# A change to a kernel

A Trainium2 kernel in raw Bass. Each change is traced through the code before it is run; then its result is given, and at the end why.

## The inputs

From the reference program:

~~~python
D_MODEL = 2048
BATCH = 1
SEQ = 256
DEPTH = 1
CHUNK = 64
MIX_WIDTH = D_MODEL
GLA_HEADS = 4
GLA_DV = MIX_WIDTH // 2 // GLA_HEADS
GLA_DK = GLA_DV // 2
GLA_GATE_RANK = 16
GLA_TAU = 16.0
RET_HEADS = 4
RET_DV = MIX_WIDTH // 2 // RET_HEADS
RET_DK = RET_DV
ROPE_BASE = 10000.0
PEER_HEADS = 8
PEER_NKEYS = 128
PEER_N = PEER_NKEYS * PEER_NKEYS
PEER_QDIM = 256
PEER_TOPK = 16
PEER_TOKEN_BLOCK = 128
LN_EPS = 1e-5
DEEPNORM_ALPHA = (2 * DEPTH) ** 0.25
DEEPNORM_BETA = (8 * DEPTH) ** -0.25
PROJ_SIZES = (GLA_HEADS * GLA_DK, GLA_HEADS * GLA_DK, GLA_HEADS * GLA_DV, GLA_HEADS * GLA_DV, GLA_GATE_RANK,
              RET_HEADS * RET_DK, RET_HEADS * RET_DK, RET_HEADS * RET_DV, RET_HEADS * RET_DV)
PROJ_COLS = sum(PROJ_SIZES)
VALUE_SLOTS = (2, 7)
kernel_name = "hybrid_gla_retention_peer_block"
_drawn_inputs = setup_inputs
def setup_inputs(seed: int = 0) -> dict:
    key = jax.random.key(seed)
    ks = jax.random.split(key, 16)
    f32 = jnp.float32
    def nrm(k, shape, scale):
        return jax.random.normal(k, shape, f32) * scale
    col_scale = jnp.concatenate([jnp.full((n,), DEEPNORM_BETA if i in VALUE_SLOTS else 1.0, f32)
                                 for i, n in enumerate(PROJ_SIZES)])
    return {
        "x": nrm(ks[0], (BATCH, SEQ, D_MODEL), 1.0),
        "w_in": nrm(ks[1], (DEPTH, D_MODEL, PROJ_COLS), D_MODEL ** -0.5) * col_scale,
        "w_gla_gate_up": nrm(ks[2], (DEPTH, GLA_GATE_RANK, GLA_HEADS * GLA_DK), GLA_GATE_RANK ** -0.5),
        "b_gla_gate": nrm(ks[3], (DEPTH, GLA_HEADS * GLA_DK), 0.1),
        "gla_norm_g": 1.0 + nrm(ks[4], (DEPTH, GLA_HEADS * GLA_DV), 0.02),
        "ret_norm_g": 1.0 + nrm(ks[5], (DEPTH, RET_HEADS * RET_DV), 0.02),
        "w_out": nrm(ks[6], (DEPTH, MIX_WIDTH, D_MODEL), MIX_WIDTH ** -0.5 * DEEPNORM_BETA),
        "ln1_g": 1.0 + nrm(ks[7], (DEPTH, D_MODEL), 0.02),
        "ln1_b": nrm(ks[8], (DEPTH, D_MODEL), 0.02),
        "w_peer_q": nrm(ks[9], (DEPTH, D_MODEL, PEER_HEADS * PEER_QDIM), D_MODEL ** -0.5),
        "peer_subkeys": nrm(ks[10], (DEPTH, PEER_HEADS, 2, PEER_NKEYS, PEER_QDIM // 2), (PEER_QDIM // 2) ** -0.5),
        "peer_u": nrm(ks[11], (DEPTH, PEER_N, D_MODEL), D_MODEL ** -0.5),
        "peer_v": nrm(ks[12], (DEPTH, PEER_N, D_MODEL), DEEPNORM_BETA),
        "ln2_g": 1.0 + nrm(ks[13], (DEPTH, D_MODEL), 0.02),
        "ln2_b": nrm(ks[14], (DEPTH, D_MODEL), 0.02),
    }
def setup_inputs(seed=0):
    import zlib
    import numpy as np
    out = dict(_drawn_inputs(seed))
    spreads = {}
    factors = {'gla_norm_g': 3.24, 'ret_norm_g': 3.302, 'ln2_g': 2.781, 'ln2_b': 2.788}
    for name, (base, spread) in spreads.items():
        noise = np.random.default_rng([zlib.crc32(name.encode()), seed]).standard_normal(out[name].shape)
        drawn = base * np.exp(spread * noise) if base else spread * noise
        out[name] = jnp.asarray(drawn.astype(out[name].dtype))
    for name, factor in factors.items():
        out[name] = (out[name] * factor).astype(out[name].dtype)
    return out
~~~

## The kernel

This version passes the check below. Parts that the changes do not touch are left out, as marked.

~~~python
import numpy as np
from contextlib import ExitStack
import concourse.bass as bass
from concourse import mybir
F32 = mybir.dt.float32
F32R = mybir.dt.float32r
U32 = mybir.dt.uint32
ALU = mybir.AluOpType
ACT = mybir.ActivationFunctionType
AX = mybir.AxisListType
P = 128
T, D = 256, 2048
TT, KT = T // P, D // P
CH = 64
NCH = T // CH
GH, GDK, GDV = 4, 128, 256
RH, RDK, RDV = 4, 256, 256
RANK = 16
PH, NK, TOPK = 8, 128, 16
COL = 512
EPS = 1e-5
ALPHA = 2 ** 0.25
LOW = -3.0e38
# ... lines 24 to 29 stand in the diff
U_UNROLL = 72
U_TWO = 48
A_END, V_END, B_END, O_END, Q_END = 6, 10, 14, 18, 22
STEPS = 8
VRING = 8
LEAD = 3
RING, HI_RING = 8, 4
LEVELS = 6
LOG_GAMMA = np.log(1.0 - 2.0 ** (-5.0 - np.arange(RH, dtype=np.float32))).astype(np.float32)
KEEP = {"ident": P, "iota": P}
MIX = {"cos": T, "sin": T, "scan": T, "masks": (LEVELS + 1) * P, "decay": 3 * RH * P}
def constants():
    c = {}
    c["ident"] = np.eye(P, dtype=np.float32)
# ... lines 44 to 52 left out
    c["masks"] = np.concatenate([*masks, m == n], axis=1)
# ... lines 54 to 56 left out
    c["decay"] = np.concatenate([b for g in LOG_GAMMA for b in tiles(g)], axis=1)
    p = np.arange(P)
    c["tok"] = np.stack([p, p // 4 * (2 * P) + p % 4], axis=1)
    pack = lambda names: np.ascontiguousarray(np.concatenate([c[k].astype(np.float32) for k in names], axis=1))
    return pack([*KEEP, "tok"]), pack(MIX)
def build(nc, x, w_in, w_up, b_gate, gla_g, ret_g, w_out, ln1_g, ln1_b, w_q, subkeys, peer_u, peer_v,
          ln2_g, ln2_b, keep_c, mix_c, out):
    ctx = ExitStack()
    with ctx:
        sem = lambda name: ctx.enter_context(nc.semaphore(name))
        base = -(-nc.sbuf_base // 64) * 64
        K = 1024
        def at(name, off, shape, dt=F32):
            return nc.alloc_sbuf_tensor_at(name, shape, dt, offset=base + off)
        BIG, HT, WRK, CST = 0, 128 * K, 160 * K, 200 * K
        act_w = at("act_w", BIG, [P, 2, T // 4, P // 2, 4])
        xT = at("xT", HT, [P, 2, KT, T], F32R)
# ... lines 74 to 79 left out
        mixc = at("mixc", WRK, [P, sum(MIX.values())])
        x_sb = at("x_sb", WRK + 13 * K, [P, TT, D])
        o_sb = at("o_sb", WRK + 13 * K, [P, TT, D])
        gains = at("gains", BIG + 96 * K, [P, D])
# ... lines 84 to 86 left out
        wup = at("wup", WRK + 37 * K, [P, GH * GDK])
# ... lines 88 to 91 left out
        q_in = at("q_in", WRK + 29 * K, [P, 4, T])
        a_far = at("a_far", WRK + 33 * K, [P, GH, P])
        q_far = at("q_far", WRK + 35 * K, [P, GH, 4, CH])
# ... lines 95 to 99 left out
        ln1g_sb, ln1b_sb = at("ln1g_sb", BIG + 48 * K, [P, D]), at("ln1b_sb", BIG + 56 * K, [P, D])
        x_again = at("x_again", BIG + 112 * K, [P, TT, D])
        h1_rows = at("h1_rows", BIG + 112 * K, [P, TT, D])
        n_perm = at("n_perm", BIG + 80 * K, [P, TT, D])
# ... lines 104 to 116 left out
        u_raw = [at(f"u_raw{s}", off, [P, 4 * COL]) for s, off in enumerate((WRK, WRK + 8 * K, BIG + 64 * K))]
        u_t = at("u_t", WRK + 16 * K, [P, UR, 4 * P])
        u_lo = at("u_lo", WRK + 16 * K, [P, UR, 4 * P], F32R)
        u_hi = at("u_hi", WRK + 28 * K, [P, UR, 4 * P], F32R)
# ... lines 121 to 125 left out
        pick_tmp = at("pick_tmp", BIG + 112 * K, [P, 4, P])
        pick_at = at("pick_at", BIG + 114 * K, [P, 2, P], U32)
        cross_sb = [at("cross_early", CST + 2560, [P, T]), at("cross_late", CST + 6656, [P, T])]
        HALF = D // 2
        v_raw = at("v_raw", WRK, [P, VRING, HALF])
        v_lo = at("v_lo", WRK, [P, VRING, HALF], F32R)
        v_hi = at("v_hi", HT, [P, 4, HALF], F32R)
        m_hi = at("m_hi", CST + 2560, [P, 2, T], F32R)
        m_lo = at("m_lo", CST, [P, 2, T], F32R)
        v_hi4 = at("v_hi4", BIG + 32 * K, [P, 8, HALF], F32R)
        m_hi4, m_lo4 = at("m_hi4", BIG + 8 * K, [P, 4, T], F32R), at("m_lo4", BIG + 12 * K, [P, 4, T], F32R)
        v_late_raw = at("v_late_raw", HT + 16 * K, [P, 4, HALF])
        v_late_lo = at("v_late_lo", HT + 16 * K, [P, 4, HALF], F32R)
        h1_again = at("h1_again", BIG + 16 * K, [P, TT, D])
# ... lines 140 to 146 stand in the diff
        NEAR = P * (P // 2) * P
        act_dram = nc.dram_tensor("act_dram", [2 * NEAR, 1], F32, kind="Internal").ap()
        act_near = act_dram[0:NEAR].rearrange("(j n) o -> j (n o)", j=P)
        act_far = act_dram[NEAR:2 * NEAR].rearrange("(i j t) o -> i j (t o)", j=P, t=P)
        at_dram = nc.dram_tensor("at_dram", [P, 2 * P], U32, kind="Internal").ap()
        gate_dram = nc.dram_tensor("gate_dram", [P, P], F32, kind="Internal").ap()
        def cols(tensor, table, name):
            off = 0
            for k, n in table.items():
                if k == name:
                    return tensor[:, off:off + n]
                off += n
        ident = cols(keepc, KEEP, "ident")
# ... lines 160 to 168 left out
        shift = small[:, 184:186]
        gmax = small[:, 184:200]
        LOW_ROW = 32
        STACK = LOW_ROW + RANK
        wup_sb = wup[0:STACK, :]
        glrT = at("glrT", CST + 4608, [P, T])
        ps = ctx.enter_context(nc.psum_tensor("ps", [P, 8, 512], F32))
        def bank(i, n=1):
            return ps[:, i:i + n, :].rearrange("p a b -> p (a b)")
        lvl_x = bank(6, 2)
        iota_ps = bank(6)[:, 0:P]
        pick = bank(2, 2).rearrange("p (n a) -> p n a", a=TOPK)
        def tile_w(half, il):
            return act_w[:, half, :, bass.ds(il, 1), :].rearrange("p q o t -> p q (o t)")
        def by_four(row):
            return row.rearrange("p (q t) -> p q t", t=4)
        def u_bank(i):
            return bank((0, 1, 7)[i % 3])
        def slot(j, f):
            return (4 * j + f) % UR
        keep_in, mix_in, glrw_in, wup_in = sem("keep_in"), sem("mix_in"), sem("glrw_in"), sem("wup_in")
        wup_zero, glr_half = sem("wup_zero"), sem("glr_half")
        x_in = [sem(f"x_in{i}") for i in range(4)]
        x_half, raw_half, hi_half, lo_half = sem("x_half"), sem("raw_half"), sem("hi_half"), sem("lo_half")
        raw_in = [sem(f"raw_in{i}") for i in range(RING)]
        step_free, hi_done, lo_done, acc_free = sem("step_free"), sem("hi_done"), sem("lo_done"), sem("acc_free")
        tr_done, tr_hi, tr_lo = sem("tr_done"), sem("tr_hi"), sem("tr_lo")
        glrw_hi, glrw_lo, glr_done, glrT_done, logit_done = (sem(n) for n in ("glrw_hi", "glrw_lo", "glr_done", "glrT_done", "logit_done"))
        logsig_act, b_done, decay_act, decay_d, decay_done = (sem(n) for n in ("logsig_act", "b_done", "decay_act", "decay_d", "decay_done"))
        lvl_diff, lvl_exp, lvl_ready, lvl_mm, lvl_acc = (sem(n) for n in ("lvl_diff", "lvl_exp", "lvl_ready", "lvl_mm", "lvl_acc"))
        far_sb, lvl_free, o_mm, o_norm = sem("far_sb"), sem("lvl_free"), sem("o_mm"), sem("o_norm")
        rot_done, rs_mm, ra_done, ro_mm, ro_norm = (sem(n) for n in ("rot_done", "rs_mm", "ra_done", "ro_mm", "ro_norm"))
        sig_done, stat_done, rstd_done, gains_in = (sem(n) for n in ("sig_done", "stat_done", "rstd_done", "gains_in"))
        x2_in, ln1_in, y_half, h1_out, h1_in, h1_made = (sem(n) for n in ("x2_in", "ln1_in", "y_half", "h1_out", "h1_in", "h1_made"))
        ln1_rows_in = sem("ln1_rows_in")
        n_block = sem("n_block")
        busy_rows = sem("busy_rows")
        sk_in, sk_mm, sk_sb, score_mm, score_sb = (sem(n) for n in ("sk_in", "sk_mm", "sk_sb", "score_mm", "score_sb"))
        soft_d, soft_e, ijg_done, ijg_mm, ijg_sb = (sem(n) for n in ("soft_d", "soft_e", "ijg_done", "ijg_mm", "ijg_sb"))
        u_in = [sem(f"u_in{s}") for s in range(3)]
        ut_done, uhi_done, ulo_done, uparts_free, gelu_done, gelu_free = (
            sem(n) for n in ("ut_done", "uhi_done", "ulo_done", "uparts_free", "gelu_done", "gelu_free"))
        cross_done, u_sum = sem("cross_done"), sem("u_sum")
        iota_done, ones_done, hot_done, spread_mm, spread_free = sem("iota_done"), sem("ones_done"), sem("hot_done"), sem("spread_mm"), sem("spread_free")
        v_in = [sem(f"v_in{i}") for i in range(4)]
        v_hi_done, m_hi_done, v_lo_done, v_free, sum_done = sem("v_hi_done"), sem("m_hi_done"), sem("v_lo_done"), sem("v_free"), sem("sum_done")
        tok_in, picks_done, picks_out, picks_in = sem("tok_in"), sem("picks_done"), sem("picks_out"), sem("picks_in")
        near_out, far_done = sem("near_out"), sem("far_done")
# ... lines 217 to 223 stand in the diff
        win = w_in[0]
        w_rows = lambda w, k: w[2 * k * P:2 * (k + 1) * P, :].rearrange("(k p) n -> p k n", p=P)
        wq_rows = w_q[0].rearrange("(q f l) n -> q l f n", q=4, f=KT)
        u_rows = peer_u[0].rearrange("(i b l) (q d) -> i q l b d", b=4, l=32, q=4)
        v_rows = peer_v[0].rearrange("(i j) d -> i j d", j=P)
        def raw_count(g):
            return 16 * (g + 1) if not isinstance(g, int) or g < O_END else 16 * O_END + 64 * (g + 1 - O_END)
        def used(g, k=STEPS - 1):
            return RING + STEPS * g + k + 1
        def freed(g):
            return g + 1 if g < A_END - 2 else g + 1 - (A_END - 2)
        block = ctx.enter_context(nc.Block())
        @block.sync
        def _(sp):
            def load_step(g, k, w, col):
                sp.wait_ge(step_free, STEPS * g + k + 1)
                sp.dma_start(raw[:, k, :].rearrange("p (k n) -> p k n", k=2), w_rows(w, k)[:, :, bass.ds(col, COL)]).then_inc(raw_in[k], 16)
# ... lines 241 to 266 left out
            for g in range(A_END, B_END):
# ... lines 268 to 276 left out
                if g == A_END + 2:
                    sp.wait_ge(lvl_acc, LEVELS)
                    sp.dma_start(gains[:, 0:D // 2], gla_g[0:1, :].to_broadcast([P, D // 2])).then_inc(gains_in, 16)
                    sp.dma_start(gains[:, D // 2:], ret_g[0:1, :].to_broadcast([P, D // 2])).then_inc(gains_in, 16)
# ... lines 281 to 284 left out
            sp.dma_start(ln1g_sb[:], ln1_g[0:1, :].to_broadcast([P, D])).then_inc(ln1_rows_in, 16)
            sp.dma_start(ln1b_sb[:], ln1_b[0:1, :].to_broadcast([P, D])).then_inc(ln1_rows_in, 16)
# ... lines 287 to 298 left out
            def load_u(i, s):
                for q in range(4):
                    sp.dma_start(u_raw[s][32 * q:32 * q + 32, :].rearrange("p (b d) -> p b d", b=4),
                                 u_rows[bass.ds(i, 1), q].rearrange("i l b d -> l (i b) d")).then_inc(u_in[s], 16)
# ... lines 303 to 314 left out
            def far_store(n, s):
                sp.wait_ge(far_done, n + 1)
                sp.dma_start(act_far[bass.ds(n, 1)].rearrange("i j t -> (i j) t"), far_act[:, s, :]).then_inc(far_out[s], 16)
# ... lines 318 to 321 left out
            with sp.Fori(P // 4 + 2, P // 2) as ii:
                for s in range(2):
                    sp.wait_ge(ut_done, ii * 8 + 4 * s - 4)
                    load_u(ii * 2 + s, s)
                    far_store(ii * 2 + s - 4 - P // 2, s)
            sp.sem_inc(v_free, VRING)
            def load_v(i, s):
                sp.dma_start(v_raw[:, 2 * s:2 * s + 2, :].rearrange("p a b -> p (a b)"), v_rows[bass.ds(i, 1)].rearrange("i j d -> j (i d)")).then_inc(v_in[s], 16)
            for s in range(2):
                sp.wait_ge(ut_done, 4 * (P - 1) + 4 * s)
                load_v(s, s)
                far_store(P // 2 - 4 + s, s)
            sp.wait_ge(uparts_free, UR + 4 * P)
            for s in range(2, 4):
# ... lines 336 to 343 stand in the diff
                    load_v(ii * 4 + s, s)
            half_row = lambda h: slice(h * HALF, (h + 1) * HALF)
            def beside(n):
                if n < 4:
                    a, c = n // 2, half_row(n % 2)
                    sp.dma_start(h1_again[:, a, c], h1_dram[a * P:(a + 1) * P, c]).then_inc(h1_in, 16)
                elif n < 6:
                    sp.dma_start(ln2b_sb[:, half_row(n - 4)], ln2_b[0:1, half_row(n - 4)].to_broadcast([P, HALF])).then_inc(last_in, 16)
            for ii in range(P // 8 + 1, P // 8 + 3):
                for s in range(4):
                    sp.wait_ge(v_free, ii * 8 + 2 * s + 2)
                    load_v(ii * 4 + s, s)
                    beside((ii - P // 8 - 1) * 4 + s)
            with sp.Fori(P // 8 + 3, P // 4 - 2) as ii:
# ... lines 358 to 364 stand in the diff
                if s >= 2:
                    sp.dma_start(v_late_raw[:, 2 * s - 4:2 * s - 2, :].rearrange("p a b -> p (a b)"), v_rows[P - 4 + s].rearrange("j d -> j d")).then_inc(v_late, 16)
            for s in range(2):
                sp.wait_ge(v_free, (P // 4 - 1) * 8 + 2 * s + 2)
                load_v(P - 4 + s, s)
            def store(a, b, done, n):
                c = slice(b * COL, (b + 1) * COL)
                sp.wait_ge(done, n)
                sp.dma_start(out[0, a * P:(a + 1) * P, c], h1_again[:, a, c]).then_inc(out_done, 16)
            for b in range(2):
                store(0, b, y_done, b + 1)
            for b in range(2):
                store(0, 2 + b, y_pool, b + 1)
# ... lines 378 to 392 left out
        def _(act):
# ... lines 394 to 511 left out
            def gelu(ii, j, far):
                act.wait_ge(u_sum, ii * 6 + j + 1)
                z = u_bank(j)[:, 0:T]
                if far:
# ... lines 516 to 518 left out
                act.activation(u_bank(j)[:, T:2 * T] if far else tile_w(0, ii * 6 + j), z if far else by_four(z), ACT.Gelu).then_inc(gelu_done, 1)
            def u_tile(ii, j, late=0, far=False):
# ... lines 521 to 523 left out
                gelu(ii, j - 2, far)
            def ones(n):
                act.activation(act_w[:, 1, 4 * n:4 * n + 4].rearrange("p q (a i) t -> p (q a) (i t)", i=P // 4), iota.unsqueeze(1).to_broadcast([P, 8, P]),
# ... lines 527 to 544 left out
            for i in range(U_TURN // 6 * 6, U_SPREAD + 2):
                u_tile(i // 6, i % 6, 1)
                if i == U_TURN + 1:
# ... lines 548 to 550 left out
                    act.dma_start(at_dram, pick_at[:].rearrange("p s k -> p (s k)")).then_inc(picks_out, 16)
# ... lines 552 to 557 left out
            for j in range(6):
                u_tile(U_SPREAD // 6 + 1, j, 1, far=True)
# ... lines 560 to 564 left out
            with act.Fori(U_SPREAD // 6 + 2, P // 6) as ii:
                for j in range(6):
                    u_tile(ii, j, 1, far=True)
            u_tile(P // 6, 0, 1, far=True)
            u_tile(P // 6, 1, 1, far=True)
            cross(P // 6, 0, 1)
            gelu(P // 6, 0, True)
            def v_first(s):
# ... lines 573 to 575 left out
                act.wait_ge(spread_free, P - U_SPREAD)
# ... lines 577 to 598 left out
                v_first(s)
            for s in range(2, 4):
                v_high(0, s, 0)
            with act.Fori(1, P // 8) as ii:
                for s in range(4):
                    v_high(ii, s, 0)
            act.wait_ge(gelu_free, P - U_SPREAD)
            with act.Fori(P // 8, P // 4 - 1) as ii:
                for s in range(4):
                    v_high(ii, s, 1)
            for s in range(4):
                v_high(P // 4 - 1, s, 1, last=True)
            def last_scaled(a, b, n):
# ... lines 612 to 618 stand in the diff
            for b in (2, 3):
                last_scaled(0, b, 1)
            for b in range(3):
                act.wait_ge(bank_read, 5 + b)
                act.activation(bank(4 + b), ln2b_sb[:, b * COL:(b + 1) * COL], ACT.Copy).then_inc(shift_ps, 1)
            last_scaled(1, 3, 2)
        def stat_block(dve, y, c):
            for a in range(TT):
                dve.bn_stats(stat6[:, 4 * a + c, :], y[:, a, c * COL:(c + 1) * COL])
        def norm_apply(dve, o, gain, shift, a, done):
            dve.scalar_tensor_tensor(o, o, mv[:, a, 0:1], gain, ALU.subtract, ALU.mult)
            dve.drain()
            dve.scalar_tensor_tensor(o, o, rstd[:, a:a + 1], shift, ALU.mult, ALU.add).then_inc(done, 1)
        def part(row, f0, n):
            return row.rearrange("p (q f l) -> p q f l", q=4, f=KT)[:, :, f0:f0 + n, :]
# ... lines 634 to 639 left out
        def _(dve):
# ... lines 641 to 655 left out
            dve.tensor_tensor(glrT[0:STACK, :], bank(4)[0:STACK, 0:T], glr_x[0:STACK, :], ALU.add).then_inc(glrT_done, 1)
# ... lines 657 to 659 left out
            for h in range(GH):
                dve.tensor_scalar(k_out[:, h, :], bank(5, 2)[:, h * T:(h + 1) * T], bias4[:, h:h + 1], 0.0, ALU.add, ALU.min)
# ... lines 662 to 665 left out
            for h in range(GH):
                dve.tensor_tensor_scan(b_cum[:, h, :], mc("scan"), k_out[:, h, :], 0.0, ALU.mult, ALU.add)
# ... lines 668 to 671 left out
            dve.tensor_tensor(chunks(lvl_q), chunks(b_cum)[:, :, CH - 1:CH].to_broadcast([P, GH * NCH, CH]), chunks(b_cum), ALU.subtract).then_inc(decay_d, 1)
            gq, gk = proj_n[:, 0:4, :], proj_n[:, 4:8, :]
            dve.wait_ge(acc_free, 2 + 2)
            dve.tensor_scalar(gq, gq, float(np.float32(GDK ** -0.5)), None, ALU.mult)
# ... lines 676 to 683 left out
            dve.tensor_tensor(q_far[:, :, 1, :], q_in[:, :, 3 * CH:4 * CH], whole(2).to_broadcast([P, GH, CH]), ALU.mult)
            dve.drain()
            dve.tensor_tensor(q_far[:, :, 2:4, :].rearrange("p h c n -> p h (c n)"), q_far[:, :, 0:2, :].rearrange("p h c n -> p h (c n)"),
                              whole(1).to_broadcast([P, GH, 2 * CH]), ALU.mult).then_inc(decay_done, 1)
            dve.drain()
            masks = mc("masks").rearrange("p (l n) -> p l n", l=LEVELS + 1)
            def gather(n):
# ... lines 691 to 693 left out
                if n == 0:
                    dve.tensor_tensor(a8, s, masks[:, LEVELS:LEVELS + 1, :].to_broadcast([P, 8, P]), ALU.mult).then_inc(lvl_free, 1)
# ... lines 696 to 698 left out
                else:
                    dve.drain()
                    dve.copy_predicated(a8, masks[:, n - 1:n, :].bitcast(U32).to_broadcast([P, 8, P]), s).then_inc(lvl_acc, 1)
            cos2, sin2 = (mc(n).unsqueeze(1).to_broadcast([P, 2, T]) for n in ("cos", "sin"))
            def rotate(g):
# ... lines 704 to 714 left out
                dve.tensor_tensor(dst[:, :, 1, :], t2, rot_tmp[:, :, 1, :], ALU.add).then_inc(rot_done, 1)
            x4 = lvl_x.rearrange("p (h t) -> p h t", h=GH)
            for l in range(LEVELS):
# ... lines 718 to 722 left out
                dve.tensor_tensor(blocks(lvl_e), bb, bb[:, :, m - 1:m].to_broadcast([P, GH * T // (2 * m), 2 * m]), ALU.subtract).then_inc(lvl_diff, 1)
# ... lines 724 to 745 left out
            for h in range(GH):
# ... lines 747 to 749 left out
                dve.tensor_tensor(o_sb[:, :, c], both_heads(h), gains[:, c].unsqueeze(1).to_broadcast([P, TT, GDV]), ALU.mult).then_inc(o_norm, 1)
# ... lines 751 to 754 left out
            dve.scalar_tensor_tensor(v4, v4, EPS, mva[:, :, 0:4, 1], ALU.add, ALU.add).then_inc(stat_done, 1)
# ... lines 756 to 760 left out
            def ret_norm():
# ... lines 762 to 765 left out
                dve.tensor_scalar(pairs(var16)[:, :, 4:8], mva[:, :, 4:8, 1], EPS, None, ALU.add).then_inc(stat_done, 1)
# ... lines 767 to 794 left out
            for g in range(B_END, O_END - 1):
                c = slice((g - B_END) * COL, (g - B_END + 1) * COL)
                dve.wait_ge(step_free, used(g))
                dve.scalar_tensor_tensor(y_sb[:, :, c], x_again[:, :, c], float(ALPHA),
                                         ps[:, 2 * (g % 2):2 * (g % 2) + 2, :], ALU.mult, ALU.add).then_inc(acc_free, 1)
                dve.drain()
                stat_block(dve, y_sb, g - B_END)
            def y_last(a):
                g, c = O_END - 1, slice(3 * COL, 4 * COL)
                ins = dve.scalar_tensor_tensor(y_sb[:, a, c], x_again[:, a, c], float(ALPHA), ps[:, 2 * (g % 2) + a, :], ALU.mult, ALU.add)
# ... lines 805 to 811 left out
                dve.tensor_scalar(var16[:, a:a + 1], mv[:, a:a + 1, 1], EPS, None, ALU.add).then_inc(ln_stat, 1)
            in_perm = lambda row, f0, n: row.rearrange("p (f q l) -> p q f l", f=KT, q=4)[:, :, f0:f0 + n, :]
# ... lines 814 to 838 left out
            for a in range(TT):
                dve.tensor_tensor(h1_rows[:, a, :], h1_rows[:, a, :], ln1b_sb[:], ALU.add).then_inc(h1_made, 1)
# ... lines 841 to 853 left out
            def route_best(stage, part):
# ... lines 855 to 868 left out
                elif stage == 3:
# ... lines 870 to 873 left out
                    for n in sums:
                        h = n % PH
                        dve.tensor_tensor(cand[:, n, :].rearrange("p (a b) -> p a b", a=TOPK),
                                          v[:, h, 0, :].unsqueeze(2).to_broadcast([P, TOPK, TOPK]),
                                          v[:, h, 1, :].unsqueeze(1).to_broadcast([P, TOPK, TOPK]), ALU.add)
# ... lines 879 to 891 left out
            def route_split():
# ... lines 893 to 898 left out
                dve.tensor_tensor(tops[:], tops[:], gmax[:].unsqueeze(2).to_broadcast([P, TT * PH, TOPK]), ALU.subtract).then_inc(soft_d, 1)
                dve.tensor_copy(sel_f[:], sel_ab[:])
            def route_pick(s, a, stage, part):
# ... lines 902 to 904 left out
                if stage == 0:
                    dve.wait_ge(iota_done, 1)
                    dve.tensor_tensor(pick, iota_ps[:, 0:TOPK].unsqueeze(1).to_broadcast([P, 4 * TOPK, TOPK]),
                                      sel_f[:, s, a * PH + h0:a * PH + h0 + 4].rearrange("p n k -> p (n k)").unsqueeze(2).to_broadcast([P, 4 * TOPK, TOPK]),
                                      ALU.is_equal)
                elif stage == 1:
                    dve.tensor_tensor(p4, p4, idx_f[:, a, h0:h0 + 4, s, :].unsqueeze(2).to_broadcast([P, 4, TOPK, TOPK]), ALU.mult)
                else:
                    dve.tensor_reduce(ijg[:, s, a, h0 * TOPK:(h0 + 4) * TOPK], pick, AX.X, ALU.add).then_inc(ijg_done, 1)
            def route_gates():
                dve.wait_ge(soft_e, 1)
                dve.drain()
                dve.tensor_reduce(gmax[:], tops[:], AX.X, ALU.add)
# ... lines 918 to 920 left out
                dve.tensor_tensor(ijg[:, 2].rearrange("p a (h k) -> p (a h) k", k=TOPK), tops[:],
                                  rstd[:].unsqueeze(2).to_broadcast([P, TT * PH, TOPK]), ALU.mult).then_inc(ijg_done, 1)
# ... lines 923 to 927 left out
            def u_add(ii, j, late=0):
                dve.wait_ge(cross_done, ii * 6 + j + 1)
                z = u_bank(j)[:, 0:T]
                dve.tensor_tensor(z, z, cross_sb[late][:], ALU.add).then_inc(u_sum, 1)
            for i in range(U_TURN // 6 * 6):
                for f in range(4):
                    u_quarter(i // 6, i % 6, f, three=6 <= i < U_TWO)
                    if i > 1 and f == 2:
                        u_add(i // 6, i % 6 - 2)
                    if i < 24 and i % 3 < 2 and f % 2:
                        n = i // 3 * 2 + i % 3
                        route_best(n % 8, 4 * (f // 2) + 2 + n // 8)
                    elif U_PICK <= i and f == 1:
                        n = i - U_PICK
                        route_pick(n // 12, n // 6 % 2, n % 3, n // 3 % 2)
                if i == 24:
                    route_split()
                elif i == 30:
                    route_gates()
# ... lines 947 to 963 stand in the diff
                dve.tensor_tensor(far, far, later, ALU.mult)
                dve.drain()
                dve.tensor_tensor(pick_at[:, 0, :], far, near, ALU.add).then_inc(picks_done, 1)
            place_picks()
            with dve.Fori(U_TURN // 6, U_SPREAD // 6) as ii:
                for j in range(6):
                    for f in range(4):
                        u_quarter(ii, j, f)
                        if f == 2:
                            u_add(ii, j - 2, 1)
            for i in range(U_SPREAD // 6 * 6, U_SPREAD):
                for f in range(4):
                    u_quarter(i // 6, i % 6, f)
                    if f == 2:
                        u_add(i // 6, i % 6 - 2, 1)
            def hot_rows(q):
                if not isinstance(q, int) or q:
                    dve.wait_ge(spread_mm, q)
                dve.tensor_tensor(hot_j[:], iota.unsqueeze(1).to_broadcast([P, 4, P]),
                                  bank(4)[:, bass.ds(T + q * 4, 4)].unsqueeze(2).to_broadcast([P, 4, P]), ALU.is_equal)
            def hot_cols(q):
                for k in range(4):
                    t = bass.ds(q * 4 + k, 1)
                    ins = dve.tensor_scalar(hot_i[:, k, :], iota_ps, pick_i[:, t], bank(5)[:, t], ALU.is_equal, ALU.mult)
                ins.then_inc(hot_done, 1)
            def spread(q, r):
                dve.drain()
                dve.wait_ge(spread_mm, q + 1)
                g4 = act_w[:, :, bass.ds(q, 1)].rearrange("p h q i t -> p h (q i) t")
# ... lines 993 to 999 left out
            def u_spread_tile(ii, j, spreads=True, weighs=True):
                q = ii * 6 + j - U_SPREAD
# ... lines 1002 to 1013 left out
            for i in range(U_SPREAD, U_UNROLL):
                if i == U_SPREAD + 2:
                    dve.wait_ge(ones_done, 16)
                    dve.wait_ge(gelu_done, U_SPREAD)
                u_spread_tile(i // 6, i % 6, spreads=i > U_SPREAD + 1, weighs=i > U_SPREAD + 2)
            with dve.Fori(U_UNROLL // 6, 16) as ii:
                for j in range(6):
                    u_spread_tile(ii, j)
            dve.wait_ge(near_out, 64)
            with dve.Fori(16, P // 6) as ii:
                for j in range(6):
                    u_spread_tile(ii, j)
            for j in range(2):
                u_spread_tile(P // 6, j)
            weigh(P // 6, -1)
            spread(P - U_SPREAD - 2, 0)
            u_add(P // 6, 0, 1)
            spread(P - U_SPREAD - 1, 1)
            weigh(P // 6, 0)
# ... lines 1033 to 1039 stand in the diff
                dve.tensor_tensor(sp_w[:, k], sp_w[:, k], sp_gate[:, k], ALU.mult)
            def v_low(ii, s, half, last=False, added=()):
                vh = [v_hi4[:, 2 * s + h, :] if last else v_hi[:, 2 * (s % 2) + h, :] for h in range(2)]
                mh, ml = (m_hi4[:, s, :], m_lo4[:, s, :]) if last else (m_hi[:, s % 2, :], m_lo[:, s % 2, :])
                late = last and s >= 2
                raw_v, lo_v = ((v_late_raw if late else v_raw), (v_late_lo if late else v_lo))
                n = 2 * s - 4 if late else 2 * s
                dve.wait_ge(v_hi_done, ii * 8 + 2 * s + 1)
                dve.tensor_tensor(lo_v[:, n, :], raw_v[:, n, :], vh[0].bitcast(F32), ALU.subtract)
                for chunk, c in added:
                    row_add(chunk, c)
                dve.wait_ge(m_hi_done, ii * 4 + s + 1)
                dve.tensor_tensor(by_four(ml), tile_w(half, ii * 4 + s - P // 2 * half), by_four(mh.bitcast(F32)), ALU.subtract).then_inc(v_lo_done, 1)
                dve.wait_ge(v_hi_done, ii * 8 + 2 * s + 2)
                dve.tensor_tensor(lo_v[:, n + 1, :], raw_v[:, n + 1, :], vh[1].bitcast(F32), ALU.subtract).then_inc(v_lo_done, 1)
            v_low(0, 0, 0)
            u_add(P // 6, 1, 1)
# ... lines 1057 to 1063 stand in the diff
            def v_low_added(ii, h, half, size=S_CHUNK):
                n = ii - S_FIRST
                weights(n, h, size)
                for s in range(4):
                    v_low(ii, s, half, added=[(n, c) for c in range(size) if c * 4 // S_CHUNK == s])
            with dve.Fori(S_FIRST // 2, P // 16) as i2:
                for h in range(2):
                    v_low_added(i2 * 2 + h, h, 0)
            with dve.Fori(P // 16, (S_FIRST + S_END) // 2 - 1) as i2:
                for h in range(2):
# ... lines 1074 to 1093 stand in the diff
                dve.drain()
                dve.bn_aggr(mv[:, a, :], stat6[:, 4 * a:4 * a + 4, :])
                dve.drain()
                dve.tensor_scalar(var16[:, a:a + 1], mv[:, a:a + 1, 1], EPS, None, ALU.add).then_inc(ln_stat, 1)
            def last_shift(a):
                dve.wait_ge(ln_rstd, 3 + a)
                dve.scalar_tensor_tensor(shift[:, a:a + 1], mv[:, a, 0:1], -1.0, rstd[:, a:a + 1], ALU.mult, ALU.mult).then_inc(shift_done, 1)
            def last_apply(a, b):
                c = slice(b * COL, (b + 1) * COL)
                dve.wait_ge(gain_ps, b + 1)
                if a:
                    dve.wait_ge(shift_ps, b + 1)
                norm_apply(dve, h1_again[:, a, c], bank(b), bank(4 + b) if a else ln2b_sb[:, c], a, y_done)
            dve.memset(power[:], -0.5)
# ... lines 1108 to 1122 left out
        def _(pool):
# ... lines 1124 to 1149 left out
            lo_steps(O_END, range(2))
            for a in range(TT):
                ln_power(1 + a, slice(a, a + 1))
            pool.wait_ge(n_block, 10)
            lo_steps(O_END, range(2, STEPS))
            with pool.Fori(O_END + 1, Q_END) as g:
                lo_steps(g, range(STEPS))
            def u_low(ii, n):
                r = n % UR
                pool.wait_ge(uhi_done, ii * 24 + n + 1)
                pool.tensor_tensor(u_lo[:, r, :], u_t[:, r, :], u_hi[:, r, :].bitcast(F32), ALU.subtract).then_inc(ulo_done, 1)
            with pool.Fori(0, P // 6) as ii:
                for n in range(24):
# ... lines 1163 to 1169 stand in the diff
                for k in range(n * S_CHUNK, min(P, (n + 1) * S_CHUNK)):
                    pool.indirect_dma_start(sp_w[:, k:k + 1], None, act_dram, bass.IndirectOffsetOnAxis(ap=sp_at[:, 0, k:k + 1], axis=0)).then_inc(act_in[n % 2], 16)
            def row_gather(n):
                for k in range(n * S_CHUNK, min(P, (n + 1) * S_CHUNK)):
# ... lines 1174 to 1180 stand in the diff
                pool.wait_ge(far_out[s], 16 * P // 4)
            pool.dma_start(sp_at[:].rearrange("p s k -> p (s k)"), at_dram).then_inc(picks_in, 16)
            pool.dma_start(sp_gate[:], gate_dram).then_inc(picks_in, 16)
            pool.wait_ge(near_out, 64)
            pool.wait_ge(picks_in, 32)
            pool.wait_ge(uparts_free, UR + 4 * P)
            act_gather(0)
            act_gather(1)
            for n in range(S_END):
                row_gather(n)
                if n + 2 < S_END:
                    act_gather(n + 2)
            def last_rest(a, b, n):
                o, c = h1_again[:, a, b * COL:(b + 1) * COL], slice(b * COL, (b + 1) * COL)
                pool.wait_ge(n_done, n)
                pool.tensor_tensor(o, o, ln2g_sb[:, c], ALU.mult)
                pool.drain()
                pool.tensor_tensor(o, o, ln2b_sb[:, c], ALU.add).then_inc(y_pool, 1)
# ... lines 1199 to 1204 left out
        def _(pe):
# ... lines 1206 to 1331 left out
            def head_out(h, near, far, ret):
                v = [proj_v[:, a, K * ret + h * GDV:K * ret + (h + 1) * GDV] for a in range(TT)]
                o = [bank(4 + h)[:, a * GDV:(a + 1) * GDV] for a in range(TT)]
                pe.matmul(o[0], near(h, 0), v[0], start=True, stop=True)
                pe.matmul(o[1], near(h, 1), v[1], start=True, stop=False)
                return pe.matmul(o[1], far(h), v[0], start=False, stop=True)
# ... lines 1338 to 1418 left out
            def spread(q, r, first):
# ... lines 1420 to 1424 left out
                ins.then_inc(spread_mm, 1)
            def u_tile(ii, j, begun=True, spreads=False, first=False, weighed=True):
                i = ii * 6 + j
                if spreads and weighed:
                    pe.wait_ge(gelu_free, i - U_SPREAD - 2)
# ... lines 1430 to 1432 left out
                for f in range(4):
                    if spreads and f == 1:
                        spread(i - U_SPREAD, j % 2, first)
# ... lines 1436 to 1461 left out
            for i in range(U_TURN, U_SPREAD):
                u_tile(i // 6, i % 6)
            for i in range(U_SPREAD, U_UNROLL):
                u_tile(i // 6, i % 6, spreads=True, first=i < U_SPREAD + 2, weighed=i > U_SPREAD + 2)
            with pe.Fori(U_UNROLL // 6, P // 6) as ii:
                for j in range(6):
                    u_tile(ii, j, spreads=True)
            for j in range(2):
                u_tile(P // 6, j, spreads=True)
            def v_products(s, h, a, start=False, last=False, stop=False, cs=range(2)):
                t = slice(a * P, (a + 1) * P)
                mh, ml = (m_hi4[:, s, t], m_lo4[:, s, t]) if last else (m_hi[:, s % 2, t], m_lo[:, s % 2, t])
                vh = v_hi4[:, 2 * s + h, :] if last else v_hi[:, 2 * (s % 2) + h, :]
# ... lines 1475 to 1481 stand in the diff
                for a in (1, 0):
                    if a == 0:
                        pe.wait_ge(gelu_free, P - U_SPREAD)
                    for h in range(2):
                        if a:
                            pe.wait_ge(v_lo_done, h + 1)
                        ins = v_products(0, h, a, start=True)
                        if a == 0:
                            ins.then_inc(v_free, 1)
            def v_tile(i, s):
                for h in range(2):
                    pe.wait_ge(v_lo_done, 2 * i + h + 1)
                    for a in range(TT):
                        ins = v_products(s, h, a)
                    ins.then_inc(v_free, 1)
            pe.wait_ge(spread_free, P - U_SPREAD)
# ... lines 1498 to 1510 left out
_INS = ["x", "w_in", "w_gla_gate_up", "b_gla_gate", "gla_norm_g", "ret_norm_g", "w_out", "ln1_g", "ln1_b",
        "w_peer_q", "peer_subkeys", "peer_u", "peer_v", "ln2_g", "ln2_b"]
def kernel(**inputs):
# ... lines 1514 to 1522 left out
    args.append(nc.dram_tensor("out_0", (1, T, D), F32, kind="ExternalOutput").ap())
# ... lines 1524 to 1526 left out
~~~

## The check

Each version is built for the chip and then run in the instruction-level simulator with its race detector on. The run must end, and the outputs must be finite and agree with the reference within bounds. A version can fail by a data race, a semaphore race, a deadlock, NaN or inf, wrong values, a read of memory that it has not written, or a refusal by the build. The simulator fills memory that was never written with NaN and refuses most reads of bytes that still belong to an earlier tile. The race detector takes semaphore waits and drains, with what follows from them, as order. Queue order serves between TensorE's matmuls and transposes, except in the row-tile case below; on another engine it does not order a compute instruction's write after an earlier compute instruction's read, whatever the distance. It also counts as data races, when nothing orders them, two engines on one PSUM bank and 32-partition quadrant, reads included; two matmuls from different row tiles of one tiling mode into one bank and quadrant; and two Pool instructions in which different Q7 cores both read or both write the same 16 partitions, the cores being counted from each operand's start partition. A wait on an engine's compute instruction covers its earlier compute instructions. Most reads of SBUF or PSUM bytes last written under another tensor's name are refused, padding included.

## Change 1, to the kernel above

~~~diff
--- before.py
+++ after.py
@@ -24,6 +24,7 @@
 GQ, GV, GLR = 0, 1024, 3072
 RQ, RV = GLR + RANK, GLR + RANK + 2048
 U_PICK, U_TURN, U_SPREAD = 25, 51, 64
+FAR = 768
 S_CHUNK, S_FIRST = 5, 2
 S_END = -(-P // S_CHUNK)
 UR = 6
@@ -140,7 +141,8 @@
         sp_at = at("sp_at", CST + 4608, [P, 2, P], U32)
         sp_gate = at("sp_gate", CST + 5632, [P, P])
         sp_w = at("sp_w", CST + 6144, [P, P])
-        sp_rows = at("sp_rows", HT + 16 * K, [P, S_CHUNK, COL])
+        sp_rows = at("sp_rows", HT + 16 * K, [P, S_CHUNK, FAR])
+        far_sum = at("far_sum", WRK + 32 * K, [P, FAR])
         ln2g_sb = at("ln2g_sb", WRK + 32 * K, [P, D])
         ln2b_sb = at("ln2b_sb", BIG, [P, D])
         h1_dram = nc.dram_tensor("h1_dram", [T, D], F32, kind="Internal").ap()
@@ -217,7 +219,7 @@
         far_out = [sem(f"far_out{s}") for s in range(2)]
         act_in = [sem(f"act_in{s}") for s in range(2)]
         row_in = [sem(f"row_in{s}") for s in range(S_CHUNK)]
-        row_added = sem("row_added")
+        row_added, far_added = sem("row_added"), sem("far_added")
         last_in, y_done, y_pool, out_done = sem("last_in"), sem("y_done"), sem("y_pool"), sem("out_done")
         v_late, bank_read, gain_ps, shift_ps, shift_done, n_done = (sem(n) for n in ("v_late", "bank_read", "gain_ps", "shift_ps", "shift_done", "n_done"))
         ln_stat, ln_rstd = sem("ln_stat"), sem("ln_rstd")
@@ -336,8 +338,6 @@
                 load_v(s, s)
             for s in range(2):
                 far_store(P // 2 - 2 + s, s)
-            sp.wait_ge(spread_mm, P - U_SPREAD)
-            sp.dma_start(ln2g_sb[:], ln2_g[0:1, :].to_broadcast([P, D])).then_inc(last_in, 16)
             with sp.Fori(1, P // 8 + 1) as ii:
                 for s in range(4):
                     sp.wait_ge(v_free, ii * 8 + 2 * s + 2)
@@ -358,7 +358,9 @@
                 for s in range(4):
                     sp.wait_ge(v_free, ii * 8 + 2 * s + 2)
                     load_v(ii * 4 + s, s)
-            sp.wait_ge(row_added, P)
+            sp.wait_ge(far_added, 1)
+            for h in range(2):
+                sp.dma_start(ln2g_sb[:, half_row(h)], ln2_g[0:1, half_row(h)].to_broadcast([P, HALF])).then_inc(last_in, 16)
             for s in range(4):
                 sp.wait_ge(v_free, (P // 4 - 2) * 8 + 2 * s + 2)
                 load_v(P - 8 + s, s)
@@ -612,7 +614,7 @@
                 act.wait_ge(shift_done, n)
                 act.activation(h1_again[:, a, b * COL:(b + 1) * COL], h1_again[:, a, b * COL:(b + 1) * COL], ACT.Identity,
                                bias=shift[:, a:a + 1], scale=rstd[:, a:a + 1]).then_inc(n_done, 1)
-            act.wait_ge(last_in, 48)
+            act.wait_ge(last_in, 64)
             for b in range(4):
                 act.wait_ge(bank_read, b + 1)
                 act.activation(bank(b), ln2g_sb[:, b * COL:(b + 1) * COL], ACT.Copy).then_inc(gain_ps, 1)
@@ -947,17 +949,16 @@
             route_pick(1, 1, 2, 1)
             def place_picks():
                 i, j = ijg[:, 0, 1, :], ijg[:, 1, 1, :]
-                near, far, later, row = (pick_tmp[:, n, :] for n in range(4))
+                near, far, later = (pick_tmp[:, n, :] for n in range(3))
                 dve.wait_ge(tok_in, 16)
                 dve.drain()
                 dve.tensor_scalar(near, j, float(P * P // 2), tok[:, 1:2], ALU.mult, ALU.add)
                 dve.tensor_scalar(far, i, float(P * P), tok[:, 0:1], ALU.mult, ALU.add)
                 dve.tensor_scalar(later, i, float(P // 2), None, ALU.is_ge)
-                dve.tensor_scalar(row, j, float(D // COL), float(D // COL - 1), ALU.mult, ALU.add)
                 dve.drain()
                 dve.scalar_tensor_tensor(near, i, 4.0, near, ALU.mult, ALU.add)
                 dve.scalar_tensor_tensor(far, j, float(P), far, ALU.mult, ALU.add)
-                dve.scalar_tensor_tensor(pick_at[:, 1, :], i, float(P * D // COL), row, ALU.mult, ALU.add)
+                dve.scalar_tensor_tensor(pick_at[:, 1, :], i, float(P), j, ALU.mult, ALU.add)
                 dve.drain()
                 dve.tensor_tensor(far, far, near, ALU.subtract)
                 dve.drain()
@@ -1033,7 +1034,7 @@
             def row_add(n, c):
                 dve.drain()
                 dve.wait_ge(row_in[c], n * 16 + 16)
-                dve.scalar_tensor_tensor(bank(7), sp_rows[:, c, :], sp_w[:, bass.ds(n * S_CHUNK + c, 1)], bank(7), ALU.mult, ALU.add).then_inc(row_added, 1)
+                dve.scalar_tensor_tensor(far_sum[:], sp_rows[:, c, :], sp_w[:, bass.ds(n * S_CHUNK + c, 1)], far_sum[:], ALU.mult, ALU.add).then_inc(row_added, 1)
             def weights(n, h, size):
                 k = slice(n * S_CHUNK, n * S_CHUNK + size) if isinstance(n, int) else bass.ds(n * S_CHUNK, size)
                 dve.wait_ge(act_in[h], (n - h) * (8 * S_CHUNK) + 16 * S_CHUNK if size == S_CHUNK else (n - h) * (8 * S_CHUNK) + 16 * size)
@@ -1057,7 +1058,7 @@
             weigh(P // 6, 1)
             for s in range(1, 4):
                 v_low(0, s, 0)
-            dve.memset(bank(7), 0.0)
+            dve.memset(far_sum[:], 0.0)
             dve.wait_ge(picks_in, 32)
             for s in range(4):
                 v_low(1, s, 0)
@@ -1074,20 +1075,23 @@
                     v_low_added(i2 * 2 + h, h, 1)
             v_low_added(S_FIRST + S_END - 2, 0, 1)
             v_low_added(S_FIRST + S_END - 1, 1, 1, P - (S_END - 1) * S_CHUNK)
+            dve.wait_ge(h1_in, 64)
+            dve.drain()
+            far = h1_again[:, 1, D - FAR:]
+            dve.scalar_tensor_tensor(far, far, float(ALPHA), far_sum[:], ALU.mult, ALU.add).then_inc(far_added, 1)
             for ii in range(S_FIRST + S_END, P // 4 - 1):
                 for s in range(4):
                     v_low(ii, s, 1)
             for s in range(4):
                 v_low(P // 4 - 1, s, 1, last=True)
-            dve.wait_ge(h1_in, 64)
-            dve.wait_ge(last_in, 48)
+            dve.wait_ge(last_in, 64)
             def last_bank(a, b):
                 c = slice(b * COL, (b + 1) * COL)
-                if 4 * a + b < 7:
+                if (a, b) != (1, 3):
                     dve.wait_ge(sum_done, 4 * a + b + 1)
-                ins = dve.scalar_tensor_tensor(h1_again[:, a, c], h1_again[:, a, c], float(ALPHA), bank(4 * a + b), ALU.mult, ALU.add)
-                if 4 * a + b < 7:
-                    ins.then_inc(bank_read, 1)
+                    n = HALF - FAR if (a, b) == (1, 2) else COL
+                    o = h1_again[:, a, b * COL:b * COL + n]
+                    dve.scalar_tensor_tensor(o, o, float(ALPHA), bank(4 * a + b)[:, 0:n], ALU.mult, ALU.add).then_inc(bank_read, 1)
                 dve.drain()
                 dve.bn_stats(stat6[:, 4 * a + b, :], h1_again[:, a, c])
             def last_moments(a):
@@ -1163,7 +1167,6 @@
                     u_low(ii, n)
             for n in range(8):
                 u_low(P // 6, n)
-            v_parts = peer_v[0].rearrange("e (c d) -> (e c) d", d=COL)
             def act_gather(n):
                 if n > 1:
                     pool.wait_ge(act_in[n % 2], 16 * S_CHUNK * (n // 2))
@@ -1174,7 +1177,7 @@
                     c = k % S_CHUNK
                     if n:
                         pool.wait_ge(row_added, k - S_CHUNK + 1)
-                    pool.indirect_dma_start(sp_rows[:, c, :], None, v_parts, bass.IndirectOffsetOnAxis(ap=sp_at[:, 1, k:k + 1], axis=0)).then_inc(row_in[c], 16)
+                    pool.indirect_dma_start(sp_rows[:, c, :], None, peer_v[0], bass.IndirectOffsetOnAxis(ap=sp_at[:, 1, k:k + 1], axis=0), element_offset=D - FAR).then_inc(row_in[c], 16)
             pool.wait_ge(spread_mm, P - U_SPREAD)
             pool.wait_ge(hot_done, P - U_SPREAD)
             for s in range(2):
@@ -1475,7 +1478,8 @@
                 vl = v_late_lo[:, 2 * s - 4 + h, :] if last and s >= 2 else v_lo[:, 2 * s + h, :]
                 for p, (m, v) in enumerate(((mh, vh), (mh, vl), (ml, vh))):
                     for c in cs if (a, h) != (1, 1) else (0,):
-                        ins = pe.matmul(bank(4 * a + 2 * h + c), m, v[:, c * 512:(c + 1) * 512], start=start and p == 0, stop=stop and p == 2)
+                        n = COL if (a, h) != (1, 1) else HALF - FAR
+                        ins = pe.matmul(bank(4 * a + 2 * h + c)[:, 0:n], m, v[:, c * COL:c * COL + n], start=start and p == 0, stop=stop and p == 2)
                 return ins
             def v_begin():
                 pe.wait_ge(gelu_free, P - U_SPREAD - 2)
~~~

### Trace

**Step 1. The hunks, in order.**
1. `FAR = 768`.
2. `sp_rows` widens to `[P, 5, 768]` at HT+16K. New `far_sum` `[P, 768]` at WRK+32K, the address of `ln2g_sb`.
3. New semaphore `far_added`.
4. SP: the early `ln2g_sb` load goes, with its wait `spread_mm >= 64`.
5. SP: the wait `row_added >= 128` becomes `far_added >= 1`, followed by two half loads of `ln2g_sb` on `last_in`.
6. ACT: the `last_in` wait goes from 48 to 64.
7. `place_picks`: `row` is dropped, the index becomes `i*128 + j`.
8. `row_add` accumulates into `far_sum` instead of `bank(7)`.
9. The memset targets `far_sum`.
10. DVE: the `h1_in` wait moves up, a new instruction folds `far_sum` into `h1_again[:, 1, 1280:]` and raises `far_added`. The `last_in` wait becomes 64. `last_bank` narrows (1,2) to 256 columns and skips the add for (1,3).
11. Pool: `v_parts` goes, the gather reads `peer_v[0]` with `element_offset=1280`.
12. PE: the matmul for (a,h)=(1,1) narrows to 256 columns of bank 6.

**Step 2. Space.** `sp_rows` takes 5·768·4 = 15360 bytes, HT+16K to HT+31K, inside the 32K of HT and above `v_hi` (HT to HT+16K). `far_sum` takes 3072 bytes, WRK+32K to WRK+35K, just past `v_raw` (8·1024·4 = 32K) and inside the range `ln2g_sb` already holds. Nothing grows the total.

**Step 3. Who used WRK+32K..35K before the memset?** `u_hi` lies at WRK+28K with 6·512·4 = 12K, so up to WRK+40K. Its 2K slots 2 (32K–34K) and 3 (34K–36K) overlap `far_sum`. Pool reads `u_hi[:, r, :]` in `u_low`. The PE matmuls on the `u` parts and the writer of `u_hi` are in lines left out.

Does the memset come after those accesses? The last tiles are 126 and 127. `slot(j, f) = (4j+f) % 6` gives slots 0,1,2,3 for tile 126 and 4,5,0,1 for tile 127. Pool's closing `for n in range(8): u_low(P // 6, n)` touches slots 2 and 3 at n = 2, 3.

Before the memset DVE runs `for s in range(1, 4): v_low(0, s, 0)`. At s = 2 it waits `v_hi_done >= 5`, at s = 3 up to 8. The high parts come from `v_raw` slots 4 to 7, which SP loads only after `sp.wait_ge(uparts_free, UR + 4 * P)`, that is 518, the release of all 512 quarters. The lines raising `uparts_free` and `v_hi_done` are left out. The printed side shows the chain's purpose: `v_raw` slots 4–7 cover WRK+16K..32K, which holds `u_t`, `u_lo` and `u_hi` slots 0 and 1. The same 518 count therefore releases slots 2 and 3, and it reaches DVE through `v_in`, ACT and `v_hi_done` ahead of the memset. A second chain exists: `u_add(P // 6, 1, 1)` waits `cross_done >= 128` earlier on DVE. The overlap is closed by the wait on 518.

Other tensors at that address (`a_far`, `q_in`, WRK+29K..35K) belong to the mixer phase, long before.

**Step 4. First read of `far_sum`.** The memset writes all 768 columns under that name. The first `row_add(0, 0)` begins with `dve.drain()`, and each later one too, so the 128 read-modify-writes are ordered. The memset in the passing code fell on PSUM and here falls on SBUF. The new `scalar_tensor_tensor` has two SBUF tensors and an SBUF pointer scalar, all starting at partition 0, which satisfies the same-start rule in the Trainium skill, "VectorE: DVE Perf Modes".

**Step 5. The gather.** Old index: `i*512 + 4j + 3` into rows of 512, that is expert `128i + j`, columns 1536–2047. New index: `128i + j` into rows of 2048, offset 1280, length 768, columns 1280–2047. For the last expert, 16383·2048 + 1280 + 768 = 16384·2048, exactly the end of `peer_v`. The index is below 2^24 and exact in fp32. `i` and `j` come from `ijg`, read before in the same function after the same drain. On `element_offset` the Trainium skill does not say, and the reading taken is its name: elements added to the indexed row's start. The slot reuse wait `row_added >= k - 4` is unchanged: k = 5 needs 1, k = 127 needs 123.

Does the wider `sp_rows` meet new neighbours? It now also covers HT+26K..31K, part of `xT` and whatever else HT held in the `u` phase. Pool gathers only after `uparts_free >= 518`, when all `u` matmuls are released. Afterwards `v_late_raw` (HT+16K..32K) overwrites it. That load formerly followed `row_added >= 128`. It now follows `far_added >= 1`, raised by a DVE instruction after a drain and after all 128 `row_add`s, each of which waited on its `row_in`. That is the stronger order.

**Step 6. `ln2g_sb` over `far_sum`.** The last read of `far_sum` is the instruction that raises `far_added`, and SP waits on it before both half loads. `last_in` now collects 2·16 from `ln2b_sb` and 2·16 from `ln2g_sb`, 64 in all, and both waits ask for 64, the full count. Pool's `last_rest` reads `ln2g_sb` after `n_done`, which ACT raises after its wait for 64.

**Step 7. Can the moved waits deadlock?** S_END = 26. The fold sits after `v_low_added(27, ...)`, tile 111. `h1_in >= 64` needs `beside(0..3)`, issued at ii = 17 after `v_free >= 144`, far earlier. The value 64 is the passing code's constant. SP's loop ends at ii = 29 (tiles to 119, last wait `v_free >= 240`, tile 115 consumed) and then waits for `far_added`. DVE raises it before tile 112 and needs only tiles up to 111, all loaded inside that loop. No cycle forms.

**Step 8. The removed wait `spread_mm >= 64` on SP.** It stood before the `ln2g_sb` load and the loop loading `v_raw`. That loop starts with `v_free >= 10`, which is 8 from SP plus 2 from PE's `v_begin`, issued after every `spread` on PE. A wait on a PE instruction covers the earlier ones, so the loop keeps that order.

**Step 9. Column bookkeeping for token tile 1.** Banks 4 and 5 hold columns 0–1023. For (1,1), c = 0, bank 6 gets `v[:, 0:256]` of half 1, columns 1024–1279. `last_bank(1, 2)` adds `bank(6)[:, 0:256]` to columns 1024–1279 with ALPHA. The fold gives columns 1280–2047 `ALPHA*h1 + far_sum` once. `last_bank(1, 3)` adds nothing. Every column is scaled exactly once. `bn_stats` on 1024–1535 and 1536–2047 follows a drain and sees finished values. `bank_read` still counts 7. Columns 256–511 of bank 6 are not read until ACT copies 512 columns of `ln2b_sb` there after `bank_read >= 7`, and `last_apply(1, 2)` reads after `shift_ps`. The narrower `start=True` matmul clears the bits of the whole bank and only one group lives there.

The fold's neighbours: a drain precedes it, and the following `v_low` calls touch neither `h1_again` nor `far_sum`. `h1_again` (BIG+16K..32K) was written by DMA under that name before `h1_in` reached 64.

**Step 10. Weighing.** No fault was followed to a failure. The riskiest new access is the memset of `far_sum` over `u_hi` slots 2 and 3, closed by `sp.wait_ge(uparts_free, UR + 4 * P)` carried to DVE through `v_hi_done`. Next is the reload of those bytes as `ln2g_sb`, closed by `sp.wait_ge(far_added, 1)`. The remaining doubt is the handling of `element_offset` with a 768-wide read from 2048-wide rows. The forecast is a pass.

Verdict before the run: it passes the check (chance of passing: 80 in 100).

### Result

The version passed the check. It also gave the right result on a Trainium2 chip.

## Why change 1 passed

A near version failed with a data race:

~~~text
PsumBankConflict: PSUM bank conflict (core 0): DVE WRITE(ps) and the earlier PE WRITE(ps) both use PSUM bank 6, partitions 0-31, and nothing orders them: the earlier instruction is PE instruction #7789 and engine DVE is only synchronized with PE instructions through #7768.
Prior Instruction I-13751 :  PE Matmult out=[dt.float32@ps_set+3072:[[4096, 128], [1, 256]]] in=[dt.float32r@v_hi_114_set+1024:[[4096, 128], [1, 256]], dt.float32r@m_lo_116_set+128:[[512, 128], [1, 128]]] start_tensor_calc=False stop_tensor_calc=False tile_size=(128, 128) tile_position=(0, 0)  update:S[v_free]++1
[cut]
~~~

From that version to this one (the hunks that bear on the fault; 4 others are left out):

~~~diff
--- before.py
+++ after.py
@@ -143,4 +143,5 @@
         sp_w = at("sp_w", CST + 6144, [P, P])
         sp_rows = at("sp_rows", HT + 16 * K, [P, S_CHUNK, FAR])
+        far_sum = at("far_sum", WRK + 32 * K, [P, FAR])
         ln2g_sb = at("ln2g_sb", WRK + 32 * K, [P, D])
         ln2b_sb = at("ln2b_sb", BIG, [P, D])
@@ -184,5 +185,4 @@
         def by_four(row):
             return row.rearrange("p (q t) -> p q t", t=4)
-        far_sum = bank(6, 2)[:, 2 * COL - FAR:2 * COL]
         def u_bank(i):
             return bank((0, 1, 7)[i % 3])
@@ -361,5 +359,7 @@
                     sp.wait_ge(v_free, ii * 8 + 2 * s + 2)
                     load_v(ii * 4 + s, s)
-            sp.wait_ge(row_added, P)
+            sp.wait_ge(far_added, 1)
+            for h in range(2):
+                sp.dma_start(ln2g_sb[:, half_row(h)], ln2_g[0:1, half_row(h)].to_broadcast([P, HALF])).then_inc(last_in, 16)
             for s in range(4):
                 sp.wait_ge(v_free, (P // 4 - 2) * 8 + 2 * s + 2)
@@ -1035,5 +1035,5 @@
                 dve.drain()
                 dve.wait_ge(row_in[c], n * 16 + 16)
-                dve.scalar_tensor_tensor(far_sum, sp_rows[:, c, :], sp_w[:, bass.ds(n * S_CHUNK + c, 1)], far_sum, ALU.mult, ALU.add).then_inc(row_added, 1)
+                dve.scalar_tensor_tensor(far_sum[:], sp_rows[:, c, :], sp_w[:, bass.ds(n * S_CHUNK + c, 1)], far_sum[:], ALU.mult, ALU.add).then_inc(row_added, 1)
             def weights(n, h, size):
                 k = slice(n * S_CHUNK, n * S_CHUNK + size) if isinstance(n, int) else bass.ds(n * S_CHUNK, size)
@@ -1059,5 +1059,5 @@
             for s in range(1, 4):
                 v_low(0, s, 0)
-            dve.memset(far_sum, 0.0)
+            dve.memset(far_sum[:], 0.0)
             dve.wait_ge(picks_in, 32)
             for s in range(4):
@@ -1076,4 +1076,8 @@
             v_low_added(S_FIRST + S_END - 2, 0, 1)
             v_low_added(S_FIRST + S_END - 1, 1, 1, P - (S_END - 1) * S_CHUNK)
+            dve.wait_ge(h1_in, 64)
+            dve.drain()
+            far = h1_again[:, 1, D - FAR:]
+            dve.scalar_tensor_tensor(far, far, float(ALPHA), far_sum[:], ALU.mult, ALU.add).then_inc(far_added, 1)
             for ii in range(S_FIRST + S_END, P // 4 - 1):
                 for s in range(4):
~~~

Token tile 1's last 768 columns are summed by DVE while PE keeps accumulating `bank(4 * a + 2 * h + c)[:, 0:n]`, which for (a, h) = (1, 1) is columns 0–255 of bank 6. Before change 1 the DVE sum, 512 columns wide, sat in `bank(7)`, which `v_products` never writes. 768 columns exceed one bank of 512.

The near version used `bank(6, 2)[:, 2 * COL - FAR:2 * COL]`: columns 256–511 of bank 6, plus bank 7. The message's matmul (`ps_set+3072`, 256 columns, `v_free`) is the (1, 1) product in bank 6. The DVE write is likely `dve.memset(far_sum, 0.0)`, otherwise a `row_add`. The rule comes from the message and from the Trainium skill, "PSUM — Partial Sum Buffer": two engines may not use one bank and quadrant unordered, even on disjoint columns. That version on a chip: not run.

`far_sum = at("far_sum", WRK + 32 * K, [P, FAR])` moves the sum to SBUF, away from PE's writes. The risk becomes the sharing of those bytes. Before the memset their last printed use is as `u_hi` slots 2 and 3, likely released through `uparts_free` at 518 (the linking lines are left out). They are `ln2g_sb` afterwards, loaded only behind `sp.wait_ge(far_added, 1)`, which the last read of `far_sum` raises.

The trace in hindsight. The forecast was right. Steps 3 and 6 decided it: both neighbours of `far_sum` at WRK+32K are ordered. One phrase is false: step 7, tiles up to 111 "all loaded inside that loop". That loop, ii = 19 to 29, loads tiles 76–119, and tiles 0–75 come from earlier loads. The absence of a cycle stands.

Step 3 rested on left-out lines (the increments of `uparts_free` and `v_hi_done`, and unprinted allocations), step 8 on the unprinted call of `v_begin`, and step 5 on a guess about `element_offset`. The correct values in the simulator and on the chip settle that guess. Step 9 said only one group lives in bank 6, without noting that DVE must also stay out of it while PE accumulates.

To carry over. When a VectorE accumulator grows past one PSUM bank while matmuls run, check each bank it would touch for TensorE writes, since disjoint columns of one bank and quadrant still collide. If it moves into reused SBUF bytes, find the wait that releases the earlier tensor and the wait that holds back the later one.
